# A change to a kernel

A Trainium2 kernel in Tile. Each change is traced through the code before it is run; then its result is given, and at the end why.

## The inputs

From the reference program:

~~~python
D_MODEL = 1024
BATCH = 1
SEQ = 1024
DEPTH = 1
GRID_W = 64
CTX_LEN = 256
D_MIX = D_MODEL
D_SGU = D_MIX // 2
SGU_HEADS = 4
SGU_HEAD_DIM = D_SGU // SGU_HEADS
CHUNK = 128
D_LRU = D_MIX - D_SGU
LRU_HEADS = 8
LRU_HEAD_DIM = D_LRU // LRU_HEADS
CONV_W = 4
CONV_PAD = (1, 2)
RG_C = 8.0
N_EXPERTS = 16
EC_FACTOR = 2
D_EXPERT = 2048
N_MOD = 6
D_IN = 2 * D_SGU + 2 * D_LRU
EPS = 1e-6
kernel_name = "hybrid_sgu_rglru_ecmoe_dit"
_drawn_inputs = setup_inputs
def setup_inputs(seed: int = 0) -> dict:
    key = jax.random.key(seed)
    ks = jax.random.split(key, 32)
    f32 = jnp.float32
    def nrm(k, shape, scale):
        return jax.random.normal(k, shape, f32) * scale
    a0 = jax.random.uniform(ks[20], (DEPTH, 2, D_LRU), f32, 0.9, 0.999)
    p = a0 ** (1.0 / RG_C)
    rg_lam = jnp.log(p) - jnp.log1p(-p)
    return {
        "x": nrm(ks[0], (BATCH, SEQ, D_MODEL), 1.0),
        "c": nrm(ks[1], (BATCH, D_MODEL), 1.0),
        "ctx": nrm(ks[2], (BATCH, CTX_LEN, D_MODEL), 1.0),
        "c_ctx": nrm(ks[3], (D_MODEL,), 1.0),
        "w_mod": nrm(ks[4], (DEPTH, D_MODEL, N_MOD * D_MODEL), 0.5 * D_MODEL ** -0.5),
        "b_mod": nrm(ks[5], (DEPTH, N_MOD * D_MODEL), 0.02),
        "norm1_g": 1.0 + nrm(ks[6], (DEPTH, D_MODEL), 0.02),
        "norm2_g": 1.0 + nrm(ks[7], (DEPTH, D_MODEL), 0.02),
        "w_in": nrm(ks[8], (DEPTH, D_MODEL, D_IN), D_MODEL ** -0.5),
        "sgu_g": 1.0 + nrm(ks[9], (DEPTH, D_SGU), 0.02),
        "sgu_w": nrm(ks[10], (DEPTH, SGU_HEADS, CHUNK, CHUNK), CHUNK ** -0.5),
        "sgu_b": 1.0 + nrm(ks[11], (DEPTH, SGU_HEADS, CHUNK), 0.02),
        "conv_w": nrm(ks[12], (DEPTH, CONV_W, D_LRU), CONV_W ** -0.5),
        "conv_b": nrm(ks[13], (DEPTH, D_LRU), 0.02),
        "rg_wa": nrm(ks[14], (DEPTH, 2, LRU_HEADS, LRU_HEAD_DIM, LRU_HEAD_DIM), LRU_HEAD_DIM ** -0.5),
        "rg_ba": nrm(ks[15], (DEPTH, 2, D_LRU), 0.02),
        "rg_wi": nrm(ks[16], (DEPTH, 2, LRU_HEADS, LRU_HEAD_DIM, LRU_HEAD_DIM), LRU_HEAD_DIM ** -0.5),
        "rg_bi": nrm(ks[17], (DEPTH, 2, D_LRU), 0.02),
        "rg_lam": rg_lam,
        "w_out": nrm(ks[18], (DEPTH, D_MIX, D_MODEL), D_MIX ** -0.5),
        "w_router": nrm(ks[19], (DEPTH, D_MODEL, N_EXPERTS), D_MODEL ** -0.5),
        "w1": nrm(ks[21], (DEPTH, N_EXPERTS, D_MODEL, D_EXPERT), D_MODEL ** -0.5),
        "w3": nrm(ks[22], (DEPTH, N_EXPERTS, D_MODEL, D_EXPERT), D_MODEL ** -0.5),
        "w2": nrm(ks[23], (DEPTH, N_EXPERTS, D_EXPERT, D_MODEL), D_EXPERT ** -0.5),
        "final_g": 1.0 + nrm(ks[24], (D_MODEL,), 0.02),
    }
def setup_inputs(seed=0):
    import zlib
    import numpy as np
    out = dict(_drawn_inputs(seed))
    spreads = {}
    factors = {'norm1_g': 4.958,
     'norm2_g': 8.0,
     'sgu_g': 8.0,
     'sgu_b': 8.0,
     'rg_ba': 8.0,
     'rg_bi': 8.0,
     'final_g': 2.839}
    for name, (base, spread) in spreads.items():
        noise = np.random.default_rng([zlib.crc32(name.encode()), seed]).standard_normal(out[name].shape)
        drawn = base * np.exp(spread * noise) if base else spread * noise
        out[name] = __import__('jax').numpy.asarray(drawn.astype(out[name].dtype))
    for name, factor in factors.items():
        out[name] = (out[name] * factor).astype(out[name].dtype)
    return out
~~~

## The kernel

This version passes the check below. Parts that the changes do not touch are left out, as marked.

~~~python
from contextlib import ExitStack
import concourse.bass as bass
import concourse.tile as tile
from concourse import mybir
from concourse._compat import with_exitstack
F32 = mybir.dt.float32
F32R = mybir.dt.float32r
BF = mybir.dt.bfloat16
I32 = mybir.dt.int32
AF = mybir.ActivationFunctionType
OP = mybir.AluOpType
AX = mybir.AxisListType
S = 1024
D = 1024
CTX = 256
NE = 16
FE = 2048
P = 128
CAP = 128
EPS = 1e-6
RAW = 12
LA = 2
class Two:
    def __init__(self, tiles, n):
        self.tiles, self.n = tiles, n
    def __getitem__(self, ix):
        i = ix[1]
        if isinstance(i, slice):
            h = i.start // self.n
            assert (i.stop - 1) // self.n == h
            i = slice(i.start - h * self.n, i.stop - h * self.n)
        else:
            h, i = divmod(i, self.n)
        return self.tiles[h][(ix[0], i) + tuple(ix[2:])]
@with_exitstack
def hybrid_layer(ctx, tc, x, c, ctxt, c_ctx, w_mod, b_mod, norm1_g, norm2_g, w_in, sgu_g, sgu_w,
                 sgu_b, conv_w, conv_b, rg_wa, rg_ba, rg_wi, rg_bi, rg_lam, w_out, w_router,
                 w1, w3, w2, final_g, out):
    nc = tc.nc
    V, A, PE, G = nc.vector, nc.scalar, nc.tensor, nc.gpsimd
    x = x[0]
    ctxt = ctxt[0]
    out = out[0]
    w_mod, w_in, w_out, w_router = w_mod[0], w_in[0], w_out[0], w_router[0]
    w1, w3, w2 = w1[0], w3[0], w2[0]
    con = ctx.enter_context(tc.tile_pool(name="con", bufs=1))
    rawp = ctx.enter_context(tc.tile_pool(name="raw", bufs=RAW))
    pss = ExitStack()
    psp = pss.enter_context(tc.tile_pool(name="ps", bufs=8, space=bass.MemoryType.PSUM))
    drp = ctx.enter_context(tc.tile_pool(name="dr", bufs=1, space=bass.MemoryType.DRAM))
    ctx.enter_context(tc.manual_schedule())
    x2d = drp.tile([S, D], F32, name="x2d")
    hx2d = drp.tile([S, D], F32, name="hx2d")
    banks = [psp, psp]
    def bank(shape, name, small=0):
        return banks[small].tile(shape, F32, name=name, tag="bk")
    def raw(shape, dt, name):
        return rawp.tile(shape, dt, name=name, tag="raw")
    def raw2(shape, dt, name):
        n = shape[1] // 2
# ... lines 61 to 66 stand in the diff
            q, h = divmod(u, 2)
            r = 4096 // w.shape[2]
            t = raw([P, 2048], F32, "raw")
# ... lines 70 to 75 stand in the diff
        plan(which, w, e)
        while pieces:
            load_next()
    def presplit(n, eng, pool=None):
        while nsplit[0] < min(len(units), n):
            s = units[nsplit[0]][1]
            hi = (pool or sp).tile([P, 2048], F32R, name="hi")
            lo = (pool or sp).tile([P, 2048], F32R, name="lo")
            A.activation(hi, s, AF.Copy)
            eng.tensor_tensor(lo, s, hi, op=OP.subtract)
            ready[nsplit[0]] = (hi, lo)
            nsplit[0] += 1
    def unit(key):
        n = nused[0]
        nused[0] += 1
        assert units[n][0] == key
        presplit(max(n + 1 + LA, min(n + 3 + LA, 8)), V)
        return ready.pop(n)
    plan("1", w1, 0)
    plan("3", w3, 0)
    ph1 = ExitStack()
    wbs, bps, p0s = ExitStack(), ExitStack(), ExitStack()
    edge = wbs.enter_context(tc.tile_pool(name="edge", bufs=1, side="right"))
    edge.tile([P, 56], F32, name="edge_pad")
    wb = wbs.enter_context(tc.tile_pool(name="wb", bufs=2, side="right"))
    bp = bps.enter_context(tc.tile_pool(name="bp", bufs=1, side="right"))
    p0 = p0s.enter_context(tc.tile_pool(name="p0", bufs=1, side="right"))
    prm = p0.tile([72, P], F32, name="prm")
    prm2 = p0.tile([56, P], F32, name="prm2")
    nc.sync.dma_start(prm[0:8], c.rearrange("o (k p) -> (o k) p", p=P))
    A.dma_start(prm[8:16], c_ctx.rearrange("(k p) -> k p", p=P))
    A.dma_start(prm[16:64], b_mod.rearrange("o (k p) -> (o k) p", p=P))
    A.dma_start(prm[64:72], norm1_g.rearrange("o (k p) -> (o k) p", p=P))
    wcols = [1024, 1280, 0, 256, 1536, 1792]
    wraw = {}
    def wblk(n):
        if n // 2 not in wraw:
            t = wb.tile([P, 8, 2 * P], F32, name="wraw")
            col = wcols[n // 2]
            nc.sync.dma_start(t, w_in[:, col:col + 2 * P].rearrange("(k p) f -> p k f", p=P))
            wraw[n // 2] = t
        return wraw[n // 2][:, :, (n % 2) * P:(n % 2 + 1) * P]
    wm0 = {}
    ctx_sb = p0.tile([P, 2, D], F32, name="ctx_sb")
    for k in range(8):
        wm0[k] = raw([P, 2048], F32, "wmod")
        nc.sync.dma_start(wm0[k], w_mod[k * P:(k + 1) * P, 0:2048])
        if k == 3:
            nc.sync.dma_start(ctx_sb, ctxt.rearrange("(t p) d -> p t d", p=P))
    wblk(0)
    xh = [raw2([P, 4, D], F32, "xh") for _ in range(2)]
    for q in range(4):
        nc.sync.dma_start(xh[q // 2][:, q % 2 * 2:q % 2 * 2 + 2],
                          x[q * 256:(q + 1) * 256].rearrange("(t p) d -> p t d", p=P))
    A.preload_act_table_set("natural_log_exp_and_others")
    jp = con.tile([P, P], I32, name="jp")
    G.iota(jp, pattern=[[1, P]], base=0, channel_multiplier=-1)
    ident = con.tile([P, P], F32, name="ident")
    V.tensor_scalar(ident, jp, 0.0, None, op0=OP.is_equal)
    iota_s = con.tile([P, P], F32, name="iota_s")
    G.iota(iota_s, pattern=[[1, P]], base=0, channel_multiplier=0,
           allow_small_or_imprecise_dtypes=True)
    tv = con.tile([P, 8, NE, 2], F32, name="tv")
    G.iota(tv[:, :, :, 0], pattern=[[P, 8], [0, NE]], base=0, channel_multiplier=1,
           allow_small_or_imprecise_dtypes=True)
    for r0, n_, src in ((72, 8, rg_lam.rearrange("o d (b p) -> (o d b) p", p=P)),
                        (80, 8, rg_ba.rearrange("o d (b p) -> (o d b) p", p=P)),
                        (88, 8, rg_bi.rearrange("o d (b p) -> (o d b) p", p=P)),
                        (96, 8, norm2_g.rearrange("o (k p) -> (o k) p", p=P)),
                        (104, 16, conv_w.rearrange("o j (b p) -> (o j b) p", p=P)),
                        (120, 4, conv_b.rearrange("o (b p) -> (o b) p", p=P)),
                        (124, 4, sgu_g.rearrange("o (b p) -> (o b) p", p=P))):
        G.dma_start(prm2[r0 - 72:r0 - 72 + n_], src)
# ... lines 149 to 156 stand in the diff
    pp = bank([P, P], "pp")
    PE.transpose(pp[:, :16], prm[:16], ident[:16, :16])
    V.tensor_copy(cc, pp[:, :16])
    def rstd(dst, ssq, m, n, gap=lambda: None):
        V.tensor_scalar(m, ssq, 1.0 / n, EPS, op0=OP.mult, op1=OP.add)
        A.activation(dst, m, AF.Ln)
        A.activation(dst, dst, AF.Exp, scale=-0.5)
        gap()
        V.tensor_mul(m, m, dst)
        gap()
        V.tensor_mul(m, m, dst)
        gap()
        V.tensor_scalar(m, m, -0.5, 1.5, op0=OP.mult, op1=OP.add)
        gap()
        V.tensor_mul(dst, dst, m)
    cs = con.tile([P, 8, 2], F32, name="cs")
    sc = p0.tile([P, 16], F32, name="sc")
    A.activation(sc, cc, AF.Exp, scale=-1.0)
    V.tensor_scalar(sc, sc, 1.0, None, op0=OP.add)
    V.reciprocal(sc, sc)
    V.tensor_mul(cs.rearrange("p k s -> p s k"), cc.rearrange("p (s k) -> p s k", s=2),
                 sc.rearrange("p (s k) -> p s k", s=2))
    cs4 = p0.tile([P, 8, 4], F32R, name="cs4")
    V.tensor_copy(cs4[:, :, 0:2], cs)
    V.tensor_sub(cs4[:, :, 2:4], cs, cs4[:, :, 0:2])
    mrow = p0.tile([4, 2048], F32, name="mrow")
    junk = p0.tile([P, D], F32, name="junk")
    def row_sq(v, o):
        A.activation(junk, v, AF.Square, accum_out=stat[:, 0, o:o + 1])
    def row_ln(o, n):
        G.tensor_scalar(stat[:, 1, o:o + n], stat[:, 0, o:o + n], 1.0 / D, EPS, op0=OP.mult, op1=OP.add)
        A.activation(stat[:, 2, o:o + n], stat[:, 1, o:o + n], AF.Ln)
        A.activation(stat[:, 2, o:o + n], stat[:, 2, o:o + n], AF.Exp, scale=-0.5)
    def row_nr(o, n):
        m, r = stat[:, 1, o:o + n], stat[:, 2, o:o + n]
        G.tensor_tensor(m, m, r, op=OP.mult)
        G.tensor_tensor(m, m, r, op=OP.mult)
        G.tensor_scalar(m, m, -0.5, 1.5, op0=OP.mult, op1=OP.add)
        G.tensor_tensor(r, r, m, op=OP.mult)
    def row_nrm(v, o):
        V.tensor_scalar(v, v, stat[:, 2, o:o + 1], None, op0=OP.mult)
    lam = prmT[:, 72:80]
    lt = p0.tile([P, 4, 8], F32, name="lt")
    c8 = con.tile([P, 2, 8], F32, name="c8")
    def lam_consts():
        V.tensor_scalar(lt[:, 0], lam, -1.0, None, op0=OP.mult)
        V.tensor_tensor(lt[:, 0], lt[:, 0], lam, op=OP.max)
        A.activation(lt[:, 1], lt[:, 0], AF.Exp, scale=-1.0)
        V.tensor_scalar(lt[:, 2], lt[:, 1], 2.0, None, op0=OP.add)
        V.reciprocal(lt[:, 2], lt[:, 2])
# ... lines 207 to 209 left out
        for n in (15, 13, 11, 9, 7, 5, 3, 1):
            G.tensor_tensor(lt[:, 3], lt[:, 3], lt[:, 2], op=OP.mult)
            G.tensor_scalar(lt[:, 3], lt[:, 3], 1.0 / n, None, op0=OP.add)
# ... lines 213 to 215 left out
        G.tensor_tensor(lt[:, 3], lt[:, 3], lt[:, 0], op=OP.add)
        G.tensor_scalar(c8[:, 0], lt[:, 3], 8.0, None, op0=OP.mult)
        G.tensor_scalar(c8[:, 1], lt[:, 3], -8.0, None, op0=OP.mult)
    def wsplit(n, eng=V):
# ... lines 220 to 222 left out
        A.activation(hi, t, AF.Copy)
        eng.tensor_tensor(lo, t, hi, op=OP.subtract)
        return hi, lo
    pm = [bank([4, 512], "pm") for _ in range(4)]
    ctr = []
    def ctx_t(kp):
        p = bank([P, 2, CTX], "tp")
        for j in range(2):
            k = 2 * kp + j
            for t in range(2):
                PE.transpose(p[:, j, t * P:(t + 1) * P], ctx_sb[:, t, k * P:(k + 1) * P], ident)
        ctr.append(p)
    for k in range(8):
        hi = p0.tile([P, 2048], F32R, name="mhi", bufs=2)
        lo = p0.tile([P, 2048], F32R, name="mlo", bufs=2)
        for c0, n_ in (((0, 4),) if k < 7 else ((0, 1), (1, 1), (2, 1), (3, 1))):
            sl = slice(c0 * 512, (c0 + n_) * 512)
            A.activation(hi[:, sl], wm0[k][:, sl], AF.Copy)
            V.tensor_sub(lo[:, sl], wm0[k][:, sl], hi[:, sl])
            for w in (hi, lo):
                for n in range(c0, c0 + n_):
                    PE.matmul(pm[n], cs4[:, k, :], w[:, n * 512:(n + 1) * 512],
                              start=(k == 0 and w is hi), stop=(k == 7 and w is lo))
        if k == 2:
            pp = bank([P, 72], "pp")
            PE.transpose(pp, prm, ident[:72, :72])
# ... lines 249 to 261 left out
    w_ = [wsplit(0), wsplit(1, G)]
    pt = bank([P, 16, 4], "pmt")
    for j in range(16):
        PE.transpose(pt[:, j], mrow[:, j * P:(j + 1) * P], ident[:4, :4])
    ctx_t(3)
    modc = con.tile([P, 16, 2], F32, name="modc")
    V.tensor_tensor(modc, pt[:, :, 0:2], prmT[:, 16:32].unsqueeze(2).to_broadcast([P, 16, 2]), op=OP.add)
    V.tensor_tensor(modc, pt[:, :, 2:4], modc, op=OP.add)
    A1 = con.tile([P, 8, 2], F32, name="A1")
    V.scalar_tensor_tensor(A1, modc[:, 8:16, :], 1.0,
                           prmT[:, 64:72].unsqueeze(2).to_broadcast([P, 8, 2]),
                           op0=OP.add, op1=OP.mult)
# ... lines 274 to 276 left out
    hcT = [raw([P, 8, CTX], F32R, n) for n in ("hch", "hcl")]
# ... lines 278 to 284 left out
    def modsplit(srcs, k, s, hi, lo):
# ... lines 286 to 288 left out
        for j, src in enumerate(srcs):
            d, sc_, sh_ = t[:, j * w:(j + 1) * w], A1[:, k + j, s:s + 1], sh1[:, k + j, s:s + 1]
            if n in (8, 9, 10, 11, 15, 19):
                A.activation(d, src, AF.Identity, bias=sh_, scale=sc_)
            else:
                V.tensor_scalar(d, src, sc_, sh_, op0=OP.mult, op1=OP.add)
        A.activation(hi, t, AF.Copy)
# ... lines 296 to 307 left out
    mcol = con.tile([P, 4, 8], F32, name="mcol")
    todo = [(g, k) for g in (0, 2, 1, 3) for k in range(8)]
    nload, ndone = [0], [0]
    def mod_load():
        n = nload[0]
        if n < len(todo):
            g, k = todo[n]
            nc.sync.dma_start(ring[:, n % 3], w_mod[k * P:(k + 1) * P, (2 + g) * D:(3 + g) * D])
            nload[0] += 1
    def mod_rows(cnt=1):
        for _ in range(cnt):
# ... lines 319 to 323 left out
            else:
                V.scalar_tensor_tensor(macc, row, cs[:, k, 0:1], macc, op0=OP.mult, op1=OP.add)
            ndone[0] += 1
            mod_load()
    def mod_cols():
        g = todo[ndone[0] - 1][0]
        p = bank([P, 8, 2], "pm")
        for j in range(8):
            PE.matmul(p[:, j], ring[:, 3, j * P:(j + 1) * P], ones, start=True, stop=True)
        V.tensor_tensor(mcol[:, g], p[:, :, 0], prmT[:, 32 + 8 * g:40 + 8 * g], op=OP.add)
    def xx_mm(b, part, w):
        p = bank([P, 512], "px")
        if part == 0:
            p = p[:, :CTX]
        cm_mm(p, w, (hcT, hxT.get(0), hxT.get(1))[part])
        XX[b, part] = p
    xp = [bank([P, 2, CTX], "px")]
    XX[0, 0], XX[1, 0] = xp[0][:, 0], xp[0][:, 1]
    for hf in range(2):
        hxT[hf] = (raw2([P, 8, 512], F32R, "hxh"), raw2([P, 8, 512], F32R, "hxl"))
    tsrc = {}
    def t_step(u):
# ... lines 346 to 349 left out
        tsrc[u] = bank([P, 512], "tp")
        for t in range(4):
            PE.transpose(tsrc[u][:, t * P:(t + 1) * P], xh[hf][:, t, k * P:(k + 1) * P], ident)
# ... lines 353 to 360 left out
    def x_step(u, n):
# ... lines 362 to 364 left out
        else:
            if k == 0:
                XX[n, 1 + hf] = bank([P, 512], "px")
            ks, act, p = (k,), hxT[hf], XX[n, 1 + hf]
        wh, wl = w_[n]
# ... lines 370 to 381 left out
    def lam_all():
        pp = bank([P, 56], "pp")
        PE.transpose(pp, prm2, ident[:56, :56])
# ... lines 385 to 389 left out
    after = {1: lambda: (sq(2), sq(3), nrm(0, 1)), 2: lambda: ln(2, 2), 3: lambda: nrm(2, 3),
             4: lambda: sq(4), 5: lambda: sq(5), 6: lambda: sq(6), 7: lambda: (sq(7), ln(4, 4)),
             8: lambda: nrm(4), 9: lambda: (nrm(5), lam_all()), 10: lambda: nrm(6), 11: lambda: nrm(7)}
# ... lines 393 to 398 left out
    for u in range(20):
        t_step(u)
        m_step(u)
        after.get(u, lambda: None)()
# ... lines 403 to 409 left out
    uT = pu.tile([P, 4, S], F32, name="uT")
    hs = raw2([P, 4, S], F32, "hs")
# ... lines 412 to 417 left out
    XB = CTX + S
    gwr = {}
    def load_gw(b):
        t = gp.tile([P, 2, 2, 64], F32, name="gwr", bufs=2)
        for ty, src in enumerate((rg_wa, rg_wi)):
# ... lines 423 to 425 left out
    def conv(b, part):
# ... lines 427 to 436 left out
        A.activation(dst, p, AF.Identity, bias=prmT[:, 120 + b:121 + b], scale=cw(1))
        V.scalar_tensor_tensor(d3[:, :, 1:], p3[:, :, :w - 1], cw(0), d3[:, :, 1:],
                               op0=OP.mult, op1=OP.add)
        V.scalar_tensor_tensor(d3[:, :, :w - 1], p3[:, :, 1:], cw(2), d3[:, :, :w - 1],
                               op0=OP.mult, op1=OP.add)
        V.scalar_tensor_tensor(d3[:, :, :w - 2], p3[:, :, 2:], cw(3), d3[:, :, :w - 2],
                               op0=OP.mult, op1=OP.add)
    XS = {}
    def xb_split(b):
# ... lines 446 to 448 left out
        A.activation(xbh, xb, AF.Copy)
        V.tensor_sub(xbl, xb, xbh)
        XS[b] = (xbh, xbl)
    def gw_split(b):
        gr_ = gwr.pop(b)
        for hh in range(2):
            pr_ = slice(hh * 64, (hh + 1) * 64)
            s_ = gr_[pr_].rearrange("p a c j -> p (a c) j")
            A.activation(gwh[pr_, :, pr_], s_, AF.Copy)
            V.tensor_sub(gwl[pr_, :, pr_], s_, gwh[pr_, :, pr_])
    def gates_a(b):
        xb = XBT.pop(b)
        xbh, xbl = XS.pop(b)
# ... lines 462 to 468 left out
        for ty, dst, pc in ((1, i, 88), (0, r, 80)):
            for dr in range(2):
                bias = prmT[:, pc + 4 * dr + b:pc + 4 * dr + b + 1]
                for s0, n in ((0, CTX), (CTX, 512), (CTX + 512, 512)):
                    p = bank([P, 512], "pg")[:, :n]
                    mm(p, ty * 2 + dr, s0, n)
                    d0 = s0 if dr == 0 else (S if s0 == 0 else s0 - CTX)
                    A.activation(dst[:, dr, d0:d0 + n], p, AF.Sigmoid, bias=bias)
        G.tensor_tensor(i[:, 0], i[:, 0], xb, op=OP.mult)
        G.tensor_tensor(i[:, 1, :S], i[:, 1, :S], xb[:, CTX:], op=OP.mult)
        G.tensor_tensor(i[:, 1, S:], i[:, 1, S:], xb[:, :CTX], op=OP.mult)
        for dr in range(2):
            j = 4 * dr + b
            A.activation(t[:, dr], r[:, dr], AF.Tanh, scale=c8[:, 1, j:j + 1])
        for dr in range(2):
            j = 4 * dr + b
            q = bp.tile([P, XB], F32, name="gq", tag="bh")
            A.activation(r[:, dr], r[:, dr], AF.Exp, scale=c8[:, 0, j:j + 1])
            V.tensor_mul(q, r[:, dr], r[:, dr])
            V.scalar_tensor_tensor(t[:, dr], q, 1.0, t[:, dr], op0=OP.add, op1=OP.mult)
        GS[b] = (r, i, t)
    def gates_sqrt(b):
# ... lines 491 to 493 left out
        A.activation(t[:, 0], t[:, 0], AF.Sqrt)
        if b < 3:
            xb_split(b + 1)
        A.activation(t[:, 1], t[:, 1], AF.Sqrt)
    def gates_b(b):
        r, i, t = GS.pop(b)
        for dr in range(2):
# ... lines 501 to 504 left out
            V.tensor_tensor_scan(o, a, d, 0.0, op0=OP.mult, op1=OP.add)
        V.tensor_add(hs[:, b], i[:, 0, CTX:], i[:, 1, :S])
    def cm_block(n, w):
        UU[n] = [bank([P, 512], "pu") for _ in range(2)]
        for hf in range(2):
            cm_mm(UU[n][hf], w, hxT[hf])
    def u_evac(b):
        p = UU.pop(4 + b)
        for hf in range(2):
            A.activation(uT[:, b, hf * 512:(hf + 1) * 512], p[hf], AF.Copy)
# ... lines 515 to 532 left out
    for b in range(3):
# ... lines 534 to 551 left out
        if b == 1:
            wu = wsplit(7)
            ring = raw2([P, 4, D], F32, "ring")
            for _ in range(3):
# ... lines 556 to 569 left out
    recT = [pr.tile([P, 4, S], F32R, name=n) for n in ("rech", "recl")]
# ... lines 571 to 573 left out
    def split_wv(h, t):
        if h == 0:
            hi = wvp.tile([P, 8, 2 * P], F32R, name="wvh")
            lo = wvp.tile([P, 8, 2 * P], F32R, name="wvl")
            for k in range(0, 8, 4):
                A.activation(hi[:, k:k + 4], t[:, k:k + 4], AF.Copy)
                V.tensor_sub(lo[:, k:k + 4], t[:, k:k + 4], hi[:, k:k + 4])
            wv[h] = [(hi[:, k], lo[:, k]) for k in range(8)]
        else:
            wv[h] = []
            for k in range(0, 8, 4):
                hi = wb.tile([P, 4, 2 * P], F32R, name="wvh1", tag="wh")
                lo = wb.tile([P, 4, 2 * P], F32R, name="wvl1", tag="wl")
                A.activation(hi, t[:, k:k + 4], AF.Copy)
# ... lines 588 to 595 left out
    def g_split(b, hf):
        t = GG.pop((b, hf))
        sl = slice(hf * 512, (hf + 1) * 512)
        A.activation(recT[0][:, b, sl], t, AF.Copy)
        V.tensor_sub(recT[1][:, b, sl], t, recT[0][:, b, sl])
    def g_evac(*bs, rows=0):
        hv = [(b, hf) for b in bs for hf in (1, 0)]
        for n, (b, hf) in enumerate(hv):
# ... lines 604 to 609 left out
    def row_bcast(dst, col):
        for h in range(2):
            p = bank([P, 512], "rb")
            for j in range(4):
                PE.transpose(p[:, j * P:(j + 1) * P],
                             col[:, 4 * h + j:4 * h + j + 1].to_broadcast([P, P]), ident)
            A.activation(dst[h] if isinstance(dst, list) else dst[:, h * 512:(h + 1) * 512], p, AF.Copy)
# ... lines 617 to 620 left out
    row_bcast(g1row, mcol[:, 0])
# ... lines 622 to 627 left out
    def v_mm(t, h):
        if h == 0:
            PV[t] = bank([P, 512], "pv")
        hi, lo = hxT[t // 4]
        ts = slice((t % 4) * P, (t % 4 + 1) * P)
# ... lines 633 to 638 left out
    def v_evac(t):
# ... lines 640 to 642 left out
        for h in range(4):
            A.activation(junk[:, h * P:(h + 1) * P], gv[:, t, h * P:(h + 1) * P], AF.Square,
                         accum_out=vst[:, 0, 4 * t + h:4 * t + h + 1])
# ... lines 646 to 652 left out
    def spatial_mm(t):
        SPA[t] = p = bank([P, 4, P], "ss")
        for h in range(4):
            PE.matmul(p[:, h], gv[:, t, h * P:(h + 1) * P], wsT[:, h], start=True, stop=True)
    def spatial_ew(t, eng=None):
        p = SPA.pop(t)
        for h in range(4):
            V.scalar_tensor_tensor(gv[:, t, h * P:(h + 1) * P], p[:, h], prmT[:, 124 + h:125 + h],
                                   brow[:, h], op0=OP.mult, op1=OP.add)
        (eng or G).tensor_tensor(uT[:, :, t * P:(t + 1) * P], uT[:, :, t * P:(t + 1) * P],
                        gv[:, t].rearrange("p (h c) -> p h c", h=4), op=OP.mult)
    YH = {}
    def y_split(t):
        yh = pe_.tile([P, 4, P], F32R, name="yh", bufs=2)
        yl = pe_.tile([P, 4, P], F32R, name="yl", bufs=2)
        A.activation(yh, uT[:, :, t * P:(t + 1) * P], AF.Copy)
        (G if t else V).tensor_tensor(yl, uT[:, :, t * P:(t + 1) * P], yh, op=OP.subtract)
        YH[t] = (yh, yl)
# ... lines 671 to 673 left out
    def load_wo2(h, k):
        t = wb.tile([P, 2, D], F32, name="wor", tag="wraw")
# ... lines 676 to 682 left out
    def split_wo(h, ts):
        wo[h] = (raw2([P, 4, D], F32R, "woh"), raw2([P, 4, D], F32R, "wol"))
        hi, lo = wo[h]
        for k0, t in ts:
            for k in range(2):
                A.activation(hi[:, k0 + k], t[:, k], AF.Copy)
# ... lines 689 to 691 left out
    for t in range(4):
# ... lines 693 to 695 left out
        if t == 2:
# ... lines 697 to 699 left out
            gv = raw2([P, 8, 512], F32, "gv")
    wsT, brow = [pr.tile([P, 512], F32, name="gg", bufs=2).rearrange("p (h q) -> p h q", h=4) for _ in range(2)]
    nc.sync.dma_start(brow.rearrange("p a b -> p (a b)"),
                      bass.AP(tensor=sgu_b.tensor, offset=sgu_b.offset, ap=[[0, P], [1, 512]]))
    p = bank([P, 4, P], "ws")
    for h in range(4):
        PE.transpose(p[:, h], wsr[:, h], ident)
# ... lines 707 to 718 left out
    A.preload_act_table_set("natural_log_exp_and_others")
# ... lines 720 to 733 left out
    A.preload_act_table_set("natural_log_exp_and_others")
# ... lines 735 to 738 left out
    pe_ = pes.enter_context(tc.tile_pool(name="pe", bufs=1, side="right"))
# ... lines 740 to 744 left out
    A2 = pe_.tile([P, D], F32, name="A2row")
    SH2 = pe_.tile([P, D], F32, name="SH2row")
    a2c = pe_.tile([P, 8], F32, name="a2c")
    wr = pe_.tile([P, 8, NE], F32, name="wr")
# ... lines 749 to 751 left out
    def x_load(t):
        XR[t] = pe_.tile([P, D], F32, name="xr", bufs=2)
# ... lines 754 to 763 left out
    WS, SS = [[v_[i % 2][:64 * len(g_)] for i, g_ in enumerate(groups)] for v_ in (WS, SS)]
    tri = pe_.tile([P, P], BF, name="tri")
    V.tensor_scalar(tri, jp, 0.0, None, op0=OP.is_gt)
    oneb = pe_.tile([P, P], BF, name="oneb")
    G.memset(oneb, 1.0)
    pre = [pe_.tile([P, 2, 12, NE], BF, name=f"pre{i}") for i in range(4)]
    for v in pre:
        G.memset(v, 0.0)
    def out_mm(t, h, ks=range(4), ns=(0, 1)):
        ts = slice(t * P, (t + 1) * P)
        if t not in PW:
            PW[t] = [bank([P, 512], "pw") for _ in range(2)]
        yh, yl = (recT[0][:, :, ts], recT[1][:, :, ts]) if h else YH[t]
        pw = PW[t]
        wh, wl = wo[h]
        for k in ks:
            st_, en = h == 1 and k == 0, h == 0 and k == 3
            for n in ns:
                PE.matmul(pw[n], yh[:, k], wh[:, k, n * 512:(n + 1) * 512], start=st_, stop=False)
            for n in ns:
                PE.matmul(pw[n], yh[:, k], wl[:, k, n * 512:(n + 1) * 512], start=False, stop=False)
            for n in ns:
                PE.matmul(pw[n], yl[:, k], wh[:, k, n * 512:(n + 1) * 512], start=False, stop=en)
    fills = []
    fills2, done2 = [], [0]
    def fill(n=1):
        for _ in range(n):
# ... lines 791 to 807 left out
        G.tensor_tensor(qkp(dst, q0, nq), qpk(v, q0, nq), qpk(A2, q0, nq), op=OP.mult)
    def norm2_a(t):
# ... lines 810 to 812 left out
        TM[t] = pe_.tile([P, D], F32, name="tm")
        scaled(TM[t], xr, 0, 4)
        nc.sync.dma_start(x2d[t * P:(t + 1) * P], xr)
        H2[t] = pe_.tile([P, D], F32, name="hx2", bufs=2)
        A.activation(H2[t], xr, AF.Square, accum_out=ss[:, t, 0:1])
    def norm2_b(t):
        hx2 = H2[t]
        tm = TM.pop(t)
        rstd(ss[:, t, 1:2], ss[:, t, 0:1], ss[:, t, 2:3], D, fill)
        fill()
        V.scalar_tensor_tensor(hx2, tm, ss[:, t, 1:2], SH2, op0=OP.mult, op1=OP.add)
        nc.sync.dma_start(hx2d[t * P:(t + 1) * P], hx2)
    HT, PL = {}, {}
    def router_t(t, hs=(0, 1)):
# ... lines 827 to 829 left out
        for h in hs:
            p = bank([P, 4, P], "ht")
            for k in range(4):
                PE.transpose(p[:, k], hx2[:, (4 * h + k) * P:(4 * h + k + 1) * P], ident)
            A.activation(HT[t][:, 4 * h:4 * h + 4], p, AF.Copy)
    def router_mm(t):
        hT = HT.pop(t)
        PL[t] = pl = bank([P, NE], "pl")
        for k in range(8):
            PE.matmul(pl, hT[:, k], wr[:, k], start=(k == 0), stop=(k == 7))
    def router_sm(t):
        pl = PL.pop(t)
        V.tensor_reduce(ss[:, t, 4:5], pl, axis=AX.X, op=OP.max, negate=True)
        ex = pe_.tile([P, NE], F32, name="ex", bufs=2)
        A.activation(ex, pl, AF.Exp, bias=ss[:, t, 4:5], accum_out=ss[:, t, 5:6])
        fill()
        V.reciprocal(ss[:, t, 6:7], ss[:, t, 5:6])
        fill()
        V.tensor_scalar(affs[:, t], ex, ss[:, t, 6:7], None, op0=OP.mult)
    def router_w(t):
        pt = bank([NE, P], "pt")
        PE.transpose(pt, affs[:, t], ident)
# ... lines 852 to 854 left out
        for h in range(2):
            A.activation(w[o + st * h:o + st * h + NE], pt[:, h * 64:(h + 1) * 64], AF.Copy)
    def bt(n, f):
        nm = "bt" if f is fills else "bt2"
# ... lines 859 to 871 left out
    def q_sort(i, dst, f=fills):
# ... lines 873 to 878 left out
        c_ = pe_.tile([n, CAP], F32, name="bc" if f is fills else "bc2")
# ... lines 880 to 902 left out
    V.scalar_tensor_tensor(a2c, mcol[:, 2], 1.0, prmT[:, 96:104], op0=OP.add, op1=OP.mult)
    row_bcast(A2, a2c)
    tm = pe_.tile([P, D], F32, name="tm")
    row_bcast(tm, mcol[:, 1])
    V.tensor_copy(qkp(SH2, 0, 4), qpk(tm, 0, 4))
    fgc = con.tile([P, 8], F32, name="fgc")
    fgr = pe_.tile([8, P], F32, name="fgr", tag="bc")
    nc.sync.dma_start(fgr, final_g.rearrange("(k p) -> k p", p=P))
    for t in range(1, 8):
# ... lines 912 to 933 left out
        if t == 1:
            spatial_mm(t + 3)
            pp = bank([P, 8], "pp")
            PE.transpose(pp, fgr, ident[:8, :8])
            V.tensor_copy(fgc, pp)
# ... lines 939 to 945 left out
    xr, hx2, tm = XR[7], pe_.tile([P, D], F32, name="hx2", bufs=2), pe_.tile([P, D], F32, name="tm")
# ... lines 947 to 960 left out
    A.activation(hx2[:, :512], xr[:, :512], AF.Square, accum_out=ss[:, 7, 0:1])
# ... lines 962 to 964 left out
    V.tensor_scalar(m, ss[:, 7, 0:1], 1.0 / D, EPS, op0=OP.mult, op1=OP.add)
# ... lines 966 to 973 left out
    A.preload_act_table_set("sqrt_and_others")
# ... lines 975 to 977 left out
    tvr = ctx.enter_context(tc.tile_pool(name="tvp", bufs=1)).tile([P, 8, NE, 4], F32R, name="tvr")
    sp = ctx.enter_context(tc.tile_pool(name="sp", bufs=LA + 1))
    res_add(7, 1)
    nc.sync.dma_start(x2d[7 * P:], xr)
    load_next(2)
    A.activation(hx2[:, 512:], xr[:, 512:], AF.Square, accum_out=ss[:, 7, 3:4])
    A.activation(rs, ss[:, 7, 3:4], AF.Sqrt, bias=m, scale=1.0 / D)
    A.preload_act_table_set("natural_log_exp_and_others")
# ... lines 986 to 989 left out
    V.reciprocal(rs, rs)
    fill(1)
    for h in range(2):
        sl = slice(h * 512, (h + 1) * 512)
        V.scalar_tensor_tensor(hx2[:, sl], tm[:, sl], rs, SH2[:, sl], op0=OP.mult, op1=OP.add)
# ... lines 995 to 1002 left out
    A.activation(tvr[:, :, :, 1], affs, AF.Copy)
    for i in (0, 3):
        A.activation(tvr[:, :, :, i], tv[:, :, :, 0], AF.Copy)
# ... lines 1006 to 1008 left out
    while fills or fills2:
        fill()
    m = bt(32, fills)
    V.tensor_tensor(m, LS[0], L5[:, ::-1], op=OP.max)
    T = pe_.tile([32, 1], F32, name="T")
    V.tensor_reduce(T, m, axis=AX.X, op=OP.min)
    pb = bank([P, 32], "pb")
    PE.transpose(pb, T.to_broadcast([32, P]), ident[:32, :32])
    tbb = pb[:, None, :NE].to_broadcast([P, 8, NE])
    ge = pe_.tile([P, 2, 8, NE], F32, name="ge")
    V.tensor_tensor(pre[0][:, 0, 4:], affs, tbb, op=OP.is_gt)
    V.tensor_tensor(pre[0][:, 1, 4:], affs, tbb, op=OP.is_equal)
    for i in range(3):
        V.tensor_add(pre[i + 1][:, :, 4:], pre[i][:, :, 4:], pre[i][:, :, 4 - 2 ** i:12 - 2 ** i])
    pg = bank([P, 8, NE], "pg")
    PE.matmul(pg, tri, pre[0][:, 0, 4:], start=True, stop=False)
    PE.matmul(pg, oneb, pre[3][:, 0, 3:11], start=False, stop=True)
    pq = bank([P, 8, NE], "pq")
    PE.matmul(pq, tri, pre[0][:, 1, 4:], start=True, stop=False)
    PE.matmul(pq, oneb, pre[3][:, 1, 3:11], start=False, stop=False)
    PE.matmul(pq, oneb, pre[3][:, 0, 11:12].to_broadcast([P, 8, NE]), start=False, stop=True)
    gt, eq = ge[:, 0], ge[:, 1]
    FAR = 4096.0
    V.scalar_tensor_tensor(gt, pg, -FAR, pre[0][:, 0, 4:], op0=OP.add, op1=OP.mult)
    V.scalar_tensor_tensor(eq, pq, -FAR, pre[0][:, 1, 4:], op0=OP.add, op1=OP.mult)
    V.scalar_tensor_tensor(pos, gt, FAR, eq, op0=OP.add, op1=OP.add)
    pes.close()
    mp = ctx.enter_context(tc.tile_pool(name="mp", bufs=1))
    sxs = ExitStack()
    sx = sxs.enter_context(tc.tile_pool(name="sx", bufs=2))
    xe, ix, xT, sg, hT = {}, {}, {}, {}, {}
    OH = {}
    def route_oh(e):
        oh = mp.tile([P, 8, P], F32R, name="oh", tag="xe", bufs=2)
        V.tensor_tensor(oh, iota_s[:, None, :].to_broadcast([P, 8, P]),
                        pos[:, :, e:e + 1].to_broadcast([P, 8, P]), op=OP.is_equal)
        OH[e] = oh
    def route(e):
        oh = OH.pop(e)
        p = bank([P, 4], "pr", 1)
        for t in range(8):
            PE.matmul(p, oh[:, t], tvr[:, t, e, :], start=(t == 0), stop=(t == 7))
        i = mp.tile([P, 1], I32, name="ix", bufs=4)
# ... lines 1052 to 1059 stand in the diff
                             in_offset=bass.IndirectOffsetOnAxis(ap=i[:, :1], axis=0))
    def transpose_x(e):
        pool = mb if e % 2 else mp
        hi = pool.tile([P, 8, P], F32R, name="xth")
        lo = pool.tile([P, 8, P], F32R, name="xtl")
        for h in range(2):
            p = bank([P, 4, P], "xp", 1)
            for k in range(4):
                PE.transpose(p[:, k], xe[e][:, (4 * h + k) * P:(4 * h + k + 1) * P], ident)
            A.activation(hi[:, 4 * h:4 * h + 4], p, AF.Copy)
            V.tensor_sub(lo[:, 4 * h:4 * h + 4], p, hi[:, 4 * h:4 * h + 4])
        xT[e] = (hi, lo)
    def up(which, e, mid):
        pt = [bank([P, 512], "h" + which) for _ in range(4)]
        hi, lo = xT[e]
        for k in range(8):
            wh, wl = unit((which, e, k))
            for bs in (((0, 1), (2, 3)) if k == 0 else ((0, 1, 2, 3),)):
                for b in bs:
                    PE.matmul(pt[b], hi[:, k], wh[:, b * 512:(b + 1) * 512], start=(k == 0), stop=False)
                for b in bs:
                    PE.matmul(pt[b], hi[:, k], wl[:, b * 512:(b + 1) * 512], start=False, stop=False)
                for b in bs:
# ... lines 1083 to 1088 stand in the diff
        A.activation(s.rearrange("t j p -> t p j"), pt[b].rearrange("t (p j) -> t p j", j=4), AF.Silu)
        sg.setdefault(e, []).append(s)
    def silu(e, pt):
        for b in range(4):
            silu1(e, pt, b)
    def hidden(e, pt):
        for b in range(4):
            s = sg[e][b]
            V.tensor_mul(s, s, pt[b].rearrange("t (p j) -> t j p", j=4))
    def transpose_h(e, bs):
        for b in bs:
            p = bank([P, 4, P], "hp", 1)
            for j in range(4):
                PE.transpose(p[:, j], sg[e][b][:, j], ident)
            hi = mb.tile([P, 4, P], F32R, name="hth", bufs=4)
            lo = mb.tile([P, 4, P], F32R, name="htl", bufs=4)
            A.activation(hi, p, AF.Copy)
            V.tensor_sub(lo, p, hi)
            hT[e, b] = (hi, lo)
    def down(e, mid={}):
        pt = [bank([P, 512], "ye") for _ in range(2)]
        for u in range(8):
            wh, wl = unit(("2", e, u))
            hi, lo = hT[e, u // 2]
            for j2 in range(2):
                j = (u % 2) * 2 + j2
                st_, en = (u == 0 and j2 == 0), (u == 7 and j2 == 1)
                for n in range(2):
                    PE.matmul(pt[n], hi[:, j], wh[:, j2 * 1024 + n * 512:j2 * 1024 + n * 512 + 512],
                              start=st_, stop=False)
                for n in range(2):
                    PE.matmul(pt[n], hi[:, j], wl[:, j2 * 1024 + n * 512:j2 * 1024 + n * 512 + 512],
                              start=False, stop=False)
                for n in range(2):
                    PE.matmul(pt[n], lo[:, j], wh[:, j2 * 1024 + n * 512:j2 * 1024 + n * 512 + 512],
# ... lines 1124 to 1138 stand in the diff
    load_next(1, G)
    while pieces:
        load_next()
    presplit(3, V)
    route_oh(1)
    presplit(4, V, sx)
    presplit(5, V, sx)
    pss.close()
    for i, n in enumerate((6, 2)):
        banks[i] = ctx.enter_context(tc.tile_pool(name=f"ps{n}", bufs=n, space=bass.MemoryType.PSUM,
# ... lines 1149 to 1154 stand in the diff
    gap = ctx.enter_context(tc.tile_pool(name="gap", bufs=1))
# ... lines 1156 to 1162 stand in the diff
            load("1", w1, e + 1)
        if e < NE - 2:
            load("2", w2, e)
        if nxt:
            load("3", w3, e + 1)
        if e == NE - 2:
            load("2", w2, e)
        if not nxt:
            load("2", w2, e)
        mid = {}
        if nxt:
            mid[2] = lambda: transpose_x(e + 1)
        if e + 2 < NE:
            mid[3] = lambda: route_oh(e + 2)
            mid[6] = lambda: route(e + 2)
        if nxt:
            hidden(e, up("3", e, mid))
            p1 = up("1", e + 1, {2: lambda: transpose_h(e, (0, 1)), 4: lambda: transpose_h(e, (2, 3))})
            if e + 2 < NE:
                down(e, {u: lambda b=b: silu1(e + 1, p1, b) for b, u in enumerate((0, 2, 4, 6))})
# ... lines 1183 to 1285 stand in the diff
_OUTS = [((1, 1024, 1024), 'float32')]
def kernel(**inputs):
    import numpy as _np
    import concourse.bacc as _bacc
    import concourse.tile as _tile
    from concourse import mybir as _mybir
    from concourse.bass_utils import run_bass_kernel_spmd as _run
    nc = _bacc.Bacc("TRN2", target_bir_lowering=False, num_devices=1)
    arrays, args = {}, []
    for name in _INS:
        a = _np.ascontiguousarray(inputs[name])
        arrays[f"in_{name}_dram"] = a
        args.append(nc.dram_tensor(f"in_{name}_dram", a.shape, _mybir.dt.from_np(a.dtype),
                                   kind="ExternalInput").ap())
    for i, (shape, dtype) in enumerate(_OUTS):
        dt = _mybir.dt.from_np(_np.dtype(dtype))
        args.append(nc.dram_tensor(f"out_{i}_dram", shape, dt, kind="ExternalOutput").ap())
    with _tile.TileContext(nc) as tc:
        hybrid_layer(tc, *args)
    r = _run(nc, [arrays], core_ids=[0])
    got = tuple(r.results[0][f"out_{i}_dram"] for i in range(len(_OUTS)))
    return got[0]
~~~

## The check

Each version is built for the chip and then run in the instruction-level simulator with its race detector on. The run must end, and the outputs must be finite and agree with the reference within bounds. A version can fail by a data race, a semaphore race, a deadlock, NaN or inf, wrong values, a read of memory that it has not written, or a refusal by the build. The simulator fills memory that was never written with NaN and refuses most reads of bytes that still belong to an earlier tile. Tile gives a tile its slot at its first write; tiles of one tag take their slots in the order in which the code first writes them, while other ready work may be reordered; a deadlock over slots is found when the kernel is built. The race detector takes semaphore waits and drains, with what follows from them, as order. Queue order serves between TensorE's matmuls and transposes, except in the row-tile case below; on another engine it does not order a compute instruction's write after an earlier compute instruction's read, whatever the distance. It also counts as data races, when nothing orders them, two engines on one PSUM bank and 32-partition quadrant, reads included; two matmuls from different row tiles of one tiling mode into one bank and quadrant; and two Pool instructions in which different Q7 cores both read or both write the same 16 partitions, the cores being counted from each operand's start partition. A wait on an engine's compute instruction covers its earlier compute instructions. Most reads of SBUF or PSUM bytes last written under another tensor's name are refused, padding included.

## Change 1, to the kernel above

~~~diff
--- before.py
+++ after.py
@@ -61,6 +61,7 @@
         return Two([raw([shape[0], n] + shape[2:], dt, name) for _ in range(2)], n)
     units, ready, pieces = [], {}, []
     nsplit, nused = [0], [0]
+    behind, at = {}, {}
     def load_next(n=1, queue=nc.sync):
         for _ in range(n):
             which, w, e, u = pieces.pop(0)
@@ -70,6 +71,7 @@
             src = w[e, q * P * r:(q + 1) * P * r, :].rearrange("(p k) f -> p (k f)", p=P)
             queue.dma_start(t, src[:, h * 2048:(h + 1) * 2048])
             units.append(((which, e, u), t))
+            behind.get((which, e, u), lambda: None)()
     def plan(which, w, e):
         pieces.extend((which, w, e, u) for u in range(8))
     def load(which, w, e):
@@ -149,8 +151,6 @@
     ones = con.tile([P, 2], F32, name="ones")
     V.memset(ones, 1.0)
     pos = con.tile([P, 8, NE], F32, name="pos")
-    epst = con.tile([P, 1], F32, name="epst")
-    V.memset(epst, EPS)
     stat = con.tile([P, 3, 10], F32, name="stat")
     prmT = con.tile([P, P], F32, name="prmT")
     cc = p0.tile([P, 16], F32, name="cc")
@@ -1052,8 +1052,6 @@
         g = mp.tile([P, 1], F32, name="gate", bufs=4)
         V.tensor_copy(i, p[:, 0:1])
         V.tensor_reduce(g, p[:, 1:3], axis=AX.X, op=OP.add)
-        if e == NE - 1:
-            V.tensor_copy(ixf, p[:, 0:1])
         ix[e] = (i, g)
         xe[e] = mp.tile([P, D], F32, name="xe", bufs=2)
         G.indirect_dma_start(out=xe[e], out_offset=None, in_=hx2d,
@@ -1083,6 +1081,8 @@
                     PE.matmul(pt[b], lo[:, k], wh[:, b * 512:(b + 1) * 512], start=False, stop=(k == 7))
             if k in mid:
                 mid[k]()
+            for f in at.get((which, e, k), ()):
+                f()
         return pt
     def silu1(e, pt, b):
         s = mb.tile([P, 4, P], F32, name="sg", bufs=4)
@@ -1124,15 +1124,63 @@
                               start=False, stop=en)
             if u in mid:
                 mid[u]()
-        ye = mb.tile([P, D], F32, name="ye")
+            for f in at.get(("2", e, u), ()):
+                f()
         i, g = ix[e]
+        if e + 1 == NE:
+            return pt, g
+        ye = mp.tile([P, D], F32, name="ye", tag="xe", bufs=2)
         for n in range(2):
             V.scalar_tensor_tensor(ye[:, n * 512:(n + 1) * 512], pt[n], g, g2row[:, n * 512:(n + 1) * 512],
                                    op0=OP.mult, op1=OP.mult)
-        if e + 1 < NE:
-            G.indirect_dma_start(out=x2d, out_offset=bass.IndirectOffsetOnAxis(ap=i[:, :1], axis=0),
-                                 in_=ye, in_offset=None, compute_op=OP.add)
-        return ye
+        G.indirect_dma_start(out=x2d, out_offset=bass.IndirectOffsetOnAxis(ap=i[:, :1], axis=0),
+                             in_=ye, in_offset=None, compute_op=OP.add)
+    fs = mp.tile([P, 4, 12], F32, name="fs")
+    FN = {}
+    def f_slot(j):
+        FN[j] = raw([P, 2, D], F32, "fn")
+        return FN[j]
+    def f_load(j):
+        nc.sync.dma_start(f_slot(j)[:, 0], x2d[j * P:(j + 1) * P])
+    def f_gather(j, e):
+        G.indirect_dma_start(out=FN[j][:, 0], out_offset=None, in_=x2d,
+                             in_offset=bass.IndirectOffsetOnAxis(ap=ix[e][0][:, :1], axis=0))
+    def f_square(j):
+        A.activation(FN[j][:, 1], FN[j][:, 0], AF.Square, scale=1.0 / 32.0, accum_out=fs[:, 0, j:j + 1])
+        m = fs[:, 1, j:j + 1]
+        V.tensor_scalar(m, fs[:, 0, j:j + 1], EPS, None, op0=OP.add)
+    def f_rstd(j):
+        m, r, t = (fs[:, i, j:j + 1] for i in (1, 2, 3))
+        V.tensor_scalar(r, m, -0.5, None, op0=OP.pow)
+        V.tensor_mul(t, m, r)
+        V.tensor_mul(t, t, r)
+        V.tensor_scalar(t, t, -0.5, 1.5, op0=OP.mult, op1=OP.add)
+        V.tensor_mul(r, r, t)
+    def f_out(j, e=None):
+        f_rstd(j)
+        o = FN[j][:, 1]
+        V.scalar_tensor_tensor(o, FN[j][:, 0], fs[:, 2, j:j + 1], fg, op0=OP.mult, op1=OP.mult)
+        if e is None:
+            nc.sync.dma_start(out[j * P:(j + 1) * P], o)
+        else:
+            f_scatter(j, e)
+    def f_scatter(j, e):
+        G.indirect_dma_start(out=out, out_offset=bass.IndirectOffsetOnAxis(ap=ix[e][0][:, :1], axis=0),
+                             in_=FN[j][:, 1], in_offset=None)
+    def when(which, e, u, *fs_):
+        at.setdefault((which, e, u), []).extend(fs_)
+    order = [(w_, e_, u_) for e in (NE - 4, NE - 3) for w_, e_ in (("1", e + 1), ("2", e), ("3", e + 1))
+             for u_ in range(8)] + [("1", NE - 1, u_) for u_ in range(8)]
+    for j in range(8):
+        behind[order[6 * j + 5]] = lambda j=j: f_load(j)
+        when(*order[6 * j + 5], lambda j=j: f_square(j))
+        when(*order[6 * j + 6], lambda j=j: f_out(j))
+    for j, n in ((8, 26), (9, 50)):
+        e = NE - 12 + j
+        behind[order[n]] = lambda j=j: f_slot(j)
+        when(*order[n], lambda j=j, e=e: f_gather(j, e))
+        when(*order[n + 4], lambda j=j: f_square(j))
+        when(*order[n + 5], lambda j=j, e=e: f_out(j, e))
     load_next(2)
     route_oh(0)
     route(0)
@@ -1149,6 +1197,8 @@
                                                   reuse_waits="tile"))
     g2row = mp.tile([P, D], F32, name="g2row")
     row_bcast(g2row, mcol[:, 3])
+    fg = mp.tile([P, D], F32, name="fg")
+    row_bcast(fg, fgc)
     transpose_x(0)
     p1 = up("1", 0, {1: lambda: route(1)})
     sxs.close()
@@ -1156,7 +1206,6 @@
     gap.tile([P, 32], F32, name="gap_pad")
     mb = ctx.enter_context(tc.tile_pool(name="mb", bufs=1))
     silu(0, p1)
-    ixf = mp.tile([P, 1], F32, name="ixf")
     for e in range(NE):
         nxt = e + 1 < NE
         if nxt:
@@ -1183,103 +1232,27 @@
             else:
                 silu(e + 1, p1)
         else:
-            A.preload_act_table_set("sqrt_and_others")
-            iw = mp.tile([P, S], F32, name="iw", tag="xe", bufs=2)
-            G.iota(iw, pattern=[[1, S]], base=0, channel_multiplier=0, allow_small_or_imprecise_dtypes=True)
-            ohT = mp.tile([P, S], F32R, name="ohT", tag="xth")
-            V.tensor_scalar(ohT, iw, ixf, None, op0=OP.is_equal)
-            fg = mp.tile([P, D], F32, name="fg", tag="xe", bufs=2)
-            row_bcast(fg, fgc)
             hidden(e, up("3", e, mid))
             down(e - 1, {u: lambda b=b: transpose_h(e, (b,)) for b, u in enumerate((1, 3, 5, 7))})
-    xf = [raw2([P, 4, D], F32, "xf") for _ in range(2)]
-    fs = mp.tile([P, 3, 8], F32, name="fs")
-    for q in range(4):
-        nc.sync.dma_start(xf[q // 2][:, q % 2 * 2:q % 2 * 2 + 2],
-                          x2d[q * 256:(q + 1) * 256].rearrange("(t p) d -> p t d", p=P))
-    ye = down(NE - 1)
-    yh = mb.tile([P, D], F32R, name="yh", tag="xth")
-    yl = mb.tile([P, D], F32R, name="yl", tag="xtl")
+    f_slot(10)
+    f_gather(10, NE - 2)
+    f_slot(11)
+    f_gather(11, NE - 1)
+    when("2", NE - 1, 5, lambda: f_square(10))
+    when("2", NE - 1, 6, lambda: f_out(10, NE - 2))
+    pt, g = down(NE - 1)
+    x, o = FN[11][:, 0], FN[11][:, 1]
     for n in range(2):
         sl = slice(n * 512, (n + 1) * 512)
-        A.activation(yh[:, sl], ye[:, sl], AF.Copy)
-        V.tensor_sub(yl[:, sl], ye[:, sl], yh[:, sl])
-    FP, XS = {}, {}
-    def spread(t, add):
-        v = xf[t // 4][:, t % 4]
-        FP[t] = [bank([P, 512], "fp") for _ in range(2)]
-        for n in range(2):
-            sl = slice(n * 512, (n + 1) * 512)
-            p = FP[t][n]
-            if add:
-                PE.matmul(p, ident, v[:, sl], start=True, stop=False)
-            PE.matmul(p, ohT[:, t * P:(t + 1) * P], yh[:, sl], start=not add, stop=False)
-            PE.matmul(p, ohT[:, t * P:(t + 1) * P], yl[:, sl], start=False, stop=True)
-        if add:
-            XS[t] = FP[t]
-    def residual(t):
-        v = xf[t // 4][:, t % 4]
-        for n in range(2):
-            V.tensor_add(v[:, n * 512:(n + 1) * 512], v[:, n * 512:(n + 1) * 512], FP[t][n])
-        XS[t] = [v]
-    fo = {}
-    def square(t):
-        if t not in fo:
-            fo[t] = raw([P, 2, D], F32, "fo")
-        w = D // len(XS[t])
-        for n, v in enumerate(XS[t]):
-            A.activation(fo[t][:, 1, n * w:(n + 1) * w], v, AF.Square, accum_out=fs[:, n, t:t + 1])
-        m = epst
-        if len(XS[t]) > 1:
-            m = fs[:, 0, t:t + 1]
-            A.activation(m, m, AF.Identity, bias=epst, scale=1.0 / D)
-        A.activation(fs[:, 2, t:t + 1], fs[:, len(XS[t]) - 1, t:t + 1], AF.Sqrt, bias=m, scale=1.0 / D)
-    GM = set()
-    def gains(t):
-        fo[t] = raw([P, 2, D], F32, "fo")
-        G.tensor_tensor(fo[t][:, 0], XS[t][0], fg, op=OP.mult)
-        GM.add(t)
-    def finish(t):
-        o, r = fo[t][:, 0], fs[:, 2, t:t + 1]
-        V.reciprocal(r, r)
-        w = D // len(XS[t])
-        for n, v in enumerate(XS[t]):
-            sl = slice(n * w, (n + 1) * w)
-            if t in GM:
-                V.tensor_scalar(o, o, r, None, op0=OP.mult)
-            else:
-                V.scalar_tensor_tensor(o[:, sl], v, r, fg[:, sl], op0=OP.mult, op1=OP.mult)
-        nc.sync.dma_start(out[t * P:(t + 1) * P], o)
-    for t, add in ((0, False), (1, False), (5, False), (2, True), (3, True)):
-        spread(t, add)
-    residual(0)
-    square(0)
-    residual(1)
-    gains(1)
-    square(1)
-    finish(0)
-    residual(5)
-    gains(5)
-    spread(6, False)
-    spread(7, False)
-    square(2)
-    finish(1)
-    square(5)
-    finish(2)
-    spread(4, True)
-    residual(6)
-    gains(6)
-    square(3)
-    finish(5)
-    finish(3)
-    square(6)
-    residual(7)
-    gains(7)
-    finish(6)
-    square(4)
-    finish(4)
-    square(7)
-    finish(7)
+        V.scalar_tensor_tensor(o[:, sl], pt[n], g, g2row[:, sl], op0=OP.mult, op1=OP.mult)
+        V.tensor_add(x[:, sl], x[:, sl], o[:, sl])
+        A.activation(o[:, sl], x[:, sl], AF.Square, scale=1.0 / 32.0, accum_out=fs[:, 2 * n, 11:12])
+    V.scalar_tensor_tensor(fs[:, 1, 11:12], fs[:, 0, 11:12], EPS, fs[:, 2, 11:12], op0=OP.add, op1=OP.add)
+    f_rstd(11)
+    for n in range(2):
+        sl = slice(n * 512, (n + 1) * 512)
+        V.scalar_tensor_tensor(o[:, sl], x[:, sl], fs[:, 2, 11:12], fg[:, sl], op0=OP.mult, op1=OP.mult)
+    f_scatter(11, NE - 1)
 _INS = ['x', 'c', 'ctx', 'c_ctx', 'w_mod', 'b_mod', 'norm1_g', 'norm2_g', 'w_in', 'sgu_g', 'sgu_w',
         'sgu_b', 'conv_w', 'conv_b', 'rg_wa', 'rg_ba', 'rg_wi', 'rg_bi', 'rg_lam', 'w_out', 'w_router',
         'w1', 'w3', 'w2', 'final_g']
~~~

### Trace

1. Hunks in order.
 - `behind, at`: two hook tables. `load_next` calls a `behind` hook after each weight DMA.
 - `epst` is removed from `con`.
 - In `route`, the `ixf` copy is removed.
 - `up` and `down` call `at` hooks after unit k or u.
 - `ye` moves from `mb` to `mp` tag `xe` (2 slots). `down(15)` returns `pt, g`.
 - New `fs` [P,4,12]. `FN` tiles [P,2,D] use tag `raw` (12 slots). New `f_load`, `f_gather`, `f_square`, `f_rstd`, `f_out`, `f_scatter`, and `order` with 56 unit keys.
 - `fg` gets its own `mp` tile, filled early.
 - The old tail (`xf`, `spread`, `finish`, `ohT`, `iw`) goes. Gathers 10 and 11 and a closing block replace it.

2. Keys. Iteration 12 loads ("1",13), ("2",12), ("3",13): `order` 0..23. Iteration 13 loads ("1",14), ("2",13), ("3",14): 24..47. ("1",15) is 48..55, the first load of iteration 14. `assert units[n][0] == key` forces consumption in load order. Index 6j+6 reaches 48, which exists, and both `up` and `down` read `at`. No key is lost.

3. Do the row values come out right if every DMA is ordered? `f_load(0..3)` are emitted at the start of iteration 12, after `down(11)`. `f_load(4..7)` are emitted at the start of iteration 13, after `down(12)`. Rows of expert 12 missing from blocks 0..3 are rewritten by slot 8 (e = 16-12+8 = 12), emitted at order[31], after `f_out(3)` at order[24]. Blocks 5..7 are written after that scatter but were read after scatter 12, so they hold it. Slot 9 (expert 13) scatters at order[55], after `f_out(7)` at 48. Slots 10 and 11 are gathered after `down(14)`, and slot 11 adds expert 15 in SBUF. The plan is consistent.

4. Index tiles. `ix` and `gate` have 4 buffers; routes end at 15, so `ix[12..15]` occupy all four and nothing overwrites them. Closed by `bufs=4`.

5. Tag `xe`, two slots. First writes run oh(e+2) at mid 3, xe(e+2) at mid 6, ye(e) at the end of `down(e)`. When ye(e) comes, oh(e+2) has been consumed by `route`, so one slot is free. When xe(e+3) comes, oh(e+3) has been consumed by `route`, so a slot is free even if ye(e)'s scatter has not ended. No cycle there.

6. Norm arithmetic. Square with scale 1/32 sums x²/1024. Slot 11 puts its halves in `fs[:, 0]` and `fs[:, 2]`, adds both and EPS into `fs[:, 1]`, and then `f_rstd` overwrites row 2 only after row 1 holds the sum. `pow` to -0.5 is followed by one Newton step. The Trainium skill does not say whether the vector ALU has `pow`; this stays a small open point. `fgc` is written long before `row_bcast(fg, fgc)`, and `fg` is written under its own name before the first `f_out`.

7. Space. `mb` loses 4 KiB (`ye`) and `mp` gains 4 KiB (`fg`); `fs` goes from 96 to 192 bytes, while `epst` and `ixf` go. Growth is small. The FN tile is 2·1024·4 = 8192 bytes, equal to a weight tile.

8. Slots of `raw`, fed by sync: does an output DMA behind the loads stop the ring? In iteration 12, 24 weight tiles and FN0..FN3 are emitted before the `out` DMA of `f_out(0)`, on the same queue. If free slots are taken from a pool, FN0..FN3 hold 4 and 8 rotate. In iteration 13, FN2..FN7 hold at most 6 while 6 rotate. The weights are released by their splits on other engines, so the queue moves on to the `out` DMAs. This closes, provided allocation is from a pool and not a fixed rotation.

9. Slot 8 differs. `behind[order[n]] = lambda j=j: f_slot(j)` only calls `tile()`. The slot is given at the first write, which is `f_gather(8, 12)` in the `at` hook of order[26], that is in `up("1", 14)` at k = 2. At that point all of iteration 13's loads stand in the code already, since the load order runs `while pieces: load_next()`. So the raw first-write order is order[24..47] with FN4..FN7 among them, then FN8. FN8 comes after ("3",14,7), and not behind ("1",14,2) as the `behind` hook suggests.

10. Count at the consumer. `when(*order[30], f_square(8))` is emitted after unit 30. `unit` has called `presplit` with n+1+LA = n+3, so splits are emitted through order[32]. Unsplit tiles are order[33..47], 15 of them. All must be first written before FN8, and only 12 slots exist, even with every FN released. Thus FN8 has no slot until at least the splits of 33 to 36 run, and in fact later because FN6 and FN7 hold slots too.

11. Those splits are `A.activation(hi, s, AF.Copy)` and `eng.tensor_tensor(lo, ...)` on ScalarE and VectorE, emitted after `A.activation(FN[8][:, 1], FN[8][:, 0], ...)` on ScalarE and after `V.tensor_scalar(m, fs[:, 0, ...])` on VectorE. If ScalarE keeps code order, the cycle is: f_square(8) waits for gather 8; gather 8 waits for a raw slot after load 47; load 47 waits for split 35 or later; that split is queued behind f_square(8). ScalarE's queue is strict FIFO by the Trainium skill's page on PSUM, so the emitted order would bind.

12. Could the builder lift ready splits above f_square(8)? Ready work may be reordered, and a split of unit 33 is ready once the `hi` slot of 30 frees; then the cycle opens. Against it stands `tc.manual_schedule()` at the top, and the code's hand interleaving (`fill`, `gap()`, `mid`), which only makes sense where code order is kept per engine. The printed lines do not define it, so this is likely, not certain.

13. Slot 9 repeats it: the gather is at order[50], after iteration 14's 24 loads. `f_square(9)` at order[54] has splits emitted through 56, leaving 15 tiles of the 24 unsplit, again over 12. Slots 10 and 11 are safe: at ("2",15,5) every load and split of the last eight units is already emitted, and 8 + 2 + FN9 = 11 tiles fit.

14. DRAM order on `out`. Row writes on sync and scatters from Pool overlap. The Trainium skill's DMA page says DMAs are ordered only by the completion semaphore. If the builder follows accesses to `out`, waits exist; a scatter names the whole of `out`. The printed lines do not show otherwise, so this is a lesser risk. `x2d` is a tile in `drp`, so its reads and scatter-adds are tracked.

15. Weighing. The values, indices, `xe` slots and space close. The fault in line is the slot cycle of steps 9 to 13, found at the build. It depends on per-engine code order under `manual_schedule`; if ready splits may pass `f_square(8)`, the version runs through. Next come `out` ordering and `pow`. The forecast is a deadlock over the `raw` slots.

Verdict before the run: it deadlocks (chance of passing: 40 in 100).

### Result

The version deadlocked.

~~~text
DeadlockException: Deadlock detected!
Tile raw_11101 (needed by I-11102, InstDMACopy from kernel.py::72) is waiting for a slot of tag 'raw' (without tag= or offset=, a tile's tag is its name) of pool 'raw' (bufs=12); all of that tag's slots are held by fn_10545, fn_10559, fn_11075, fn_11089, raw_11083, raw_11085, raw_11087, raw_11091, raw_11093, raw_11095, raw_11097, raw_11099.
If the tiles on a line above must be live at the same time, raise bufs= for their tag or give some of them another tag.
  line 1276, in kernel: with _tile.TileContext(nc) as tc:
~~~

## Trying a fix

Steps 9 to 11 found it. By the id spacing, raw_11101 is load 41; raw_11083 to raw_11099 are the eight unsplit tiles 33 to 40, queued behind `f_square(8)`; the four fn tiles are FN2 to FN5. The gathers must be written inside the loads; slot 9 likewise.

~~~diff
--- before.py
+++ after.py
@@ -1178,6 +1178,5 @@
     for j, n in ((8, 26), (9, 50)):
         e = NE - 12 + j
-        behind[order[n]] = lambda j=j: f_slot(j)
-        when(*order[n], lambda j=j, e=e: f_gather(j, e))
+        behind[order[n]] = lambda j=j, e=e: (f_slot(j), f_gather(j, e))
         when(*order[n + 4], lambda j=j: f_square(j))
         when(*order[n + 5], lambda j=j, e=e: f_out(j, e))
~~~

FN8's first write now follows load 26: tiles 18 to 26, FN2, FN3 and FN8 make 12. FN7 is the tightest: FN2 to FN6, FN8, tiles 43 to 47 and itself, 12 again, reachable once split 42 runs at unit 40. FN9 follows load 50, after expert 13's scatter, and also fits at 12. The risks are Pool waiting on `out` writes behind sync loads, and `pow` values, neither of which the build had yet reached. Chance of passing: 71 in 100.

The patched version was refused by the build.

~~~text
DOES NOT COMPILE: (TensorScalarPtr: I-10886)Source Kernel "kernel:"File "kernel.py",line 1154 [INTERNAL_ERROR] [NCC_IXCG864] ISA check failed
 6# 0x000055EB04E4059B in bin/walrus_driver
[cut]
~~~

### A second try, on top of the first

The slot deadlock is gone: the build now gets past Tile and stops in code generation, where a fault that the first one hid shows. Counted from the hunk header +1124, line 1154 is `V.tensor_scalar(r, m, -0.5, None, op0=OP.pow)` in `f_rstd`, a line of change 1. The message names a TensorScalarPtr that fails the ISA check. Tensor, shape, dtype and immediate are of a kind with the line `V.tensor_scalar(m, ...)` in `f_square`; the op `pow` is what differs, the point that step 6 left open. The message gives no operand and is cut. A repair has to supply a first guess of m to the -0.5 from ops already built. `AF.Sqrt` with `V.reciprocal` serves in the kernel for `rs`, and the Newton step can stay. No other printed line uses `pow`.

~~~diff
--- before.py
+++ after.py
@@ -1152,5 +1152,6 @@
     def f_rstd(j):
         m, r, t = (fs[:, i, j:j + 1] for i in (1, 2, 3))
-        V.tensor_scalar(r, m, -0.5, None, op0=OP.pow)
+        A.activation(r, m, AF.Sqrt)
+        V.reciprocal(r, r)
         V.tensor_mul(t, m, r)
         V.tensor_mul(t, t, r)
~~~

Both ops are already in the passing kernel, and m is positive through EPS, so the guess is finite and the Newton step refines it. The table is loaded for Sqrt and again for Silu. ScalarE waits here only for m, whose producer is written earlier and needs no new `raw` slot, so no slot cycle returns. What remains is the simulator's first run of the scatters to `out`, their order against the row writes, and the values. Chance of passing: 77 in 100.

The patched version passed the check.

The patched version passes, so both faults are gone in the simulator, and the slots, space, values and `out` order held; it was not run on a chip. The patch cures them. It gives up an inverse root that stayed off ScalarE: `f_rstd` now puts a Sqrt there among the Silus, and FN8 and FN9 take their slots earlier. Slot 9's move was not tested alone.

## Why change 1 failed

The rule that decides the case: tiles of one tag are first written in code order. It is a stated rule of the check; `RAW = 12` stands in the code. Before the change no hook stood among the expert loops' loads, and `xf` and `fo` took `raw` slots only after the last weight load, so no reader of a late `raw` tile stood in front of the splits that free the ring.

A second leg tightens the ring: `nc.sync.dma_start(out[...], o)` for FN2 to FN5 sits on sync behind iteration 13's loads, so those slots stay held. Moving these stores alone would not open the cycle, since the 15 unsplit tiles exceed 12 slots even with every `fn` released.

The second fault has its own rule: an op that Tile accepts must still pass the back end's ISA check for its instruction. Code generation comes after the slots are settled, so the deadlock hid it.

On a chip. The build stops while the instructions are being ordered, so no program exists and nothing reaches a chip.

The trace in hindsight. The forecast was right. Steps 9 to 11 decided it, and recounted they hold.

Step 8 is false: "so the queue moves on to the `out` DMAs". Sync stops at a load, likely `order[41]`, and four `fn` tiles stay held with their stores likely behind it.

Step 12's doubt is settled for this case: ready splits were not lifted over the cycle. Step 13's second cycle, at slot 9, was not reached; the patch moved that gather as well, so no run shows it alone.

Step 6's small open point was a second fault: the back end refused the `pow` line, and the version with Sqrt and a reciprocal in its place passed. The order of `out` writes (step 14) held in the patched version's run.

To carry over. When a new tile joins a ring's tag, place it at its first write, not its `tile()` call, and count the loads emitted before it whose releases stand behind its reader. Count as held, too, slots whose freeing store sits behind the waiting loads on their queue. An op with no use in the passing kernel is an open question until code generation has accepted it.
